# A change to a kernel

A Trainium2 kernel in raw Bass. Each change is traced through the code before it is run; then its result is given, and at the end why.

## The inputs

From the reference program:

~~~python
D_MODEL = 1024
BATCH = 1
SEQ = 512
DEPTH = 2
HEAD_DIM = 64
FOX_HEADS = 6
DIFF_HEADS = 4
DIFF_QK_DIM = 32
DIFF_V_DIM = 64
DSA_HEADS = 6
DSA_KV_DIM = 64
IDX_HEADS = 4
IDX_DIM = 64
DSA_TOPK = 256
ROPE_THETA = 500000.0
ROPE_FRACTION = 4
Q_BLOCK = 128
NORM_EPS = 1e-6
FFN_HIDDEN = -(-8 * D_MODEL // (3 * 256)) * 256
MIX_WIDTH = FOX_HEADS * HEAD_DIM + DIFF_HEADS * DIFF_V_DIM + DSA_HEADS * HEAD_DIM
SPLIT_SIZES = (
    FOX_HEADS * HEAD_DIM,
    FOX_HEADS * HEAD_DIM,
    FOX_HEADS * HEAD_DIM,
    FOX_HEADS,
    DIFF_HEADS * 2 * DIFF_QK_DIM,
    DIFF_HEADS * 2 * DIFF_QK_DIM,
    DIFF_HEADS * DIFF_V_DIM,
    DSA_HEADS * HEAD_DIM,
    DSA_KV_DIM,
    DSA_KV_DIM,
    IDX_HEADS * IDX_DIM,
    IDX_DIM,
    IDX_HEADS,
)
IN_WIDTH = sum(SPLIT_SIZES)
GRID_W = 64
CTX_LEN = 256
ROPE_THETA_2 = 10000.0
A_HEADS = 8
A_KV_HEADS = 2
A_WINDOW = 128
A_BLOCK = 128
B_HEADS = 8
B_Q_LORA = 384
B_KV_LORA = 256
B_NOPE = 64
B_ROPE = 32
B_V = 64
B_BLOCK = 128
def setup_inputs(seed=0):
    out = dict(first_inputs(seed))
    for name, value in second_inputs(seed + 1).items():
        if name != "x":
            out[name + "_2"] = value
    return out
def setup_inputs(seed=0):
    import zlib
    import numpy as np
    out = dict(_drawn_inputs(seed))
    spreads = {}
    factors = {'attn_norm': 4.018,
     'fox_qn': 8.0,
     'fox_kn': 8.0,
     'diff_qn': 8.0,
     'diff_kn': 8.0,
     'diff_lk1': 4.837,
     'diff_lq2': 2.741,
     'diff_subln': 8.0,
     'dsa_qn': 8.0,
     'dsa_kn': 8.0,
     'ffn_norm': 4.813,
     'ctx_2': 3.185,
     'ada_b_2': 8.0,
     'norm_g_2': 8.0,
     'a_sink_2': 8.0,
     'b_q_norm_g_2': 8.0,
     'b_w_uq_2': 5.306,
     'b_kv_norm_g_2': 8.0,
     'c_rpb_2': 8.0}
    for name, (base, spread) in spreads.items():
        noise = np.random.default_rng([zlib.crc32(name.encode()), seed]).standard_normal(out[name].shape)
        drawn = base * np.exp(spread * noise) if base else spread * noise
        out[name] = __import__('jax').numpy.asarray(drawn.astype(out[name].dtype))
    for name, factor in factors.items():
        out[name] = (out[name] * factor).astype(out[name].dtype)
    return out
~~~

## The kernel

This version passes the check below. Parts that the changes do not touch are left out, as marked.

~~~python
from contextlib import ExitStack
import numpy as np
import concourse.bass as bass
from concourse import mybir
F32 = mybir.dt.float32
F32R = mybir.dt.float32r
ALU = mybir.AluOpType
ACT = mybir.ActivationFunctionType
AX = mybir.AxisListType
ds = bass.ds
P = 128
DM = 1024
KD = DM // P
S = 512
# ... lines 15 to 96 left out
class Base(dict):
    def add(self, counts, times=1):
        for k, v in counts.items():
            self[k] = self[k] + v * times
# ... lines 101 to 114 left out
def build_program(nc, I, consts, out):
    ctx = ExitStack()
    with ctx:
# ... lines 118 to 150 left out
        R = X0 + KD * S * 4
# ... lines 152 to 193 left out
        square_sum = at("square_sum", [P, S], F32, R + 126976)
# ... lines 195 to 261 left out
        sig = Signals()
        sig.x_loaded = semaphore("x_loaded")
        sig.x_half0 = semaphore("x_half0")
        sig.x_half1 = semaphore("x_half1")
        sig.consts = semaphore("consts")
        sig.pad_done = semaphore("pad_done")
        sig.pad_store = semaphore("pad_store")
        sig.out_stored = semaphore("out_stored")
        sig.w_high_done = semaphore("w_high_done")
        sig.w_low_done = semaphore("w_low_done")
        sig.w_used = semaphore("w_used")
        sig.bank_done = semaphore("bank_done")
        sig.evac_act = semaphore("evac_act")
        sig.evac_vec = semaphore("evac_vec")
        sig.sq_ready = semaphore("sq_ready")
        sig.sq_added = semaphore("sq_added")
        sig.ctx_copied = semaphore("ctx_copied")
        sig.gate_scaled = semaphore("gate_scaled")
        sig.silu_scaled = semaphore("silu_scaled")
        sig.sum_step = semaphore("sum_step")
        sig.root_ready = semaphore("root_ready")
        sig.inv_ready = semaphore("inv_ready")
        sig.full_ready = semaphore("full_ready")
        sig.part_high = semaphore("part_high")
        sig.part_low = semaphore("part_low")
        sig.ctx_part = semaphore("ctx_part")
        sig.staged_ready = semaphore("staged_ready")
        sig.qk_bank = semaphore("qk_bank")
        sig.qk_ready = semaphore("qk_ready")
        sig.scores_ready = semaphore("scores_ready")
        sig.max_ready = semaphore("max_ready")
        sig.probs_ready = semaphore("probs_ready")
        sig.probs_turned = semaphore("probs_turned")
        sig.turned_ready = semaphore("turned_ready")
        sig.turned_second = semaphore("turned_second")
        sig.sum_inverse = semaphore("sum_inverse")
        sig.o_ready = semaphore("o_ready")
        sig.o_done = semaphore("o_done")
        sig.prep_act = semaphore("prep_act")
        sig.prep_vec = semaphore("prep_vec")
        sig.prep_inverse = semaphore("prep_inverse")
        sig.prep_pool = semaphore("prep_pool")
        sig.prep_pe = semaphore("prep_pe")
        sig.z_store0 = semaphore("z_store0")
        sig.z_store1 = semaphore("z_store1")
        sig.z_load0 = semaphore("z_load0")
        sig.silu_ready = semaphore("silu_ready")
        sig.prod_ready = semaphore("prod_ready")
        sig.bias_load0 = semaphore("bias_load0")
        sig.bias_load1 = semaphore("bias_load1")
        sig.bias_masked = semaphore("bias_masked")
        sig.pool_prep = semaphore("pool_prep")
        sig.mod_ready = semaphore("mod_ready")
        sig.side_landed = semaphore("side_landed")
        sig.ada_landed0 = semaphore("ada_landed0")
        sig.ada_landed1 = semaphore("ada_landed1")
        sig.ada_half = semaphore("ada_half")
        sig.ada_added = semaphore("ada_added")
        sig.ada_done = semaphore("ada_done")
        sig.ada_taken = semaphore("ada_taken")
        sig.cond_ready = semaphore("cond_ready")
        sig.x_turned = semaphore("x_turned")
        sig.x_copied = semaphore("x_copied")
        sig.idx_staged = semaphore("idx_staged")
        sig.idx_turned = semaphore("idx_turned")
        sig.idx_copied = semaphore("idx_copied")
        sig.idx_scores = semaphore("idx_scores")
        sig.idx_relu = semaphore("idx_relu")
        sig.idx_used = semaphore("idx_used")
        sig.combined = semaphore("combined")
        sig.inverse_wide = semaphore("inverse_wide")
        sig.wide_ready = semaphore("wide_ready")
        sig.o_scaled = semaphore("o_scaled")
        sig.fold_ready = semaphore("fold_ready")
        sig.fold_taken = semaphore("fold_taken")
        sig.pair_squared = semaphore("pair_squared")
        sig.pair_summed = semaphore("pair_summed")
        sig.pair_rooted = semaphore("pair_rooted")
        sig.pair_inverse = semaphore("pair_inverse")
        sig.pair_wide = semaphore("pair_wide")
        sig.pair_done = semaphore("pair_done")
        sig.keep_ready = semaphore("keep_ready")
        sig.half_scored = semaphore("half_scored")
        sig.sink_ready = semaphore("sink_ready")
        sig.sink_exp = semaphore("sink_exp")
        sig.rope_staged = semaphore("rope_staged")
        sig.keys_staged = semaphore("keys_staged")
        sig.pair_staged = semaphore("pair_staged")
# ... lines 350 to 500 left out
        class Modulation:
# ... lines 502 to 509 left out
            def multiply(self, e, B, g, half, ch):
# ... lines 511 to 513 left out
                for k in range(4 * half, 4 * half + 4):
                    ch.wait(e)
                    for v in range(2):
# ... lines 517 to 519 left out
                        else:
                            ins = e.scalar_tensor_tensor(out=acc, in0=w, scalar=c, in1=acc, op0=ALU.mult, op1=ALU.add)
# ... lines 522 to 535 left out
            def take(self, e, B, L, g):
# ... lines 537 to 539 left out
                e.tensor_tensor(mod[:].rearrange("p l k v -> p (l k) v")[:, at:at + self.SHARE, :],
                                ps[:, 7, 0:2 * self.SHARE].rearrange("p (k v) -> p k v", v=2),
                                cols[:, VEC_AT["ada_b_2"] + at:VEC_AT["ada_b_2"] + at + self.SHARE].unsqueeze(2).to_broadcast([P, self.SHARE, 2]),
                                ALU.add).then_inc(sig.ada_taken, 1)
# ... lines 544 to 621 left out
        class AddOut(Evac):
# ... lines 623 to 628 left out
            def vector(self, e, B, L, st, i, ch):
                follow, last = Base(B), self.follow and i == st.groups - 1
                follow.add(st.counts)
                for n, m, t0, nt in st.order():
# ... lines 633 to 635 left out
                    if self.gate is None:
                        e.tensor_tensor(x, ps[:, bank, 0:nt], x, ALU.add).then_inc(sig.evac_vec, 1)
                    else:
                        g = mod[:, self.gate, 16 + k, (0 if t0 == 0 else 1):(1 if t0 == 0 else 2)]
                        e.scalar_tensor_tensor(out=x, in0=ps[:, bank, 0:nt], scalar=g, in1=x, op0=ALU.mult, op1=ALU.add).then_inc(sig.evac_vec, 1)
# ... lines 641 to 677 left out
        class GateUp(Product):
# ... lines 679 to 688 left out
            def sync(self, e, B, L, ch):
                for b, i, odd in self.each(B):
# ... lines 691 to 693 left out
                    if i == 0:
                        e.wait_ge(sig.sq_ready, B["sq_ready"])
# ... lines 696 to 718 left out
            def gpsimd(self, e, B, L, ch):
                for b, i, odd in self.each(B):
                    self.evac.gpsimd(e, b, L, self, i, ch)
# ... lines 722 to 764 left out
            def gpsimd(self, e, B, L, st, i, ch):
                for m in range(2):
                    e.wait_ge(sig.silu_ready, B["silu_ready"] + m + 1)
                    e.tensor_tensor(gated[:, m, :], gated[:, m, :], inv_wide[:], ALU.mult).then_inc(sig.silu_scaled, 1)
# ... lines 769 to 776 left out
                    self.need(e, B, st, 2 + m)
                    e.tensor_tensor(gated[:, m, :], ps[:, st.bank(i, 2 + m), :], gated[:, m, :], ALU.mult).then_inc(sig.prod_ready, 1)
                for m in range(2):
                    e.wait_ge(sig.part_high, B["part_high"] + m + 1)
                    e.tensor_tensor(act_lo[:, i * 2 + m, :], gated[:, m, :], act_hi[:, i * 2 + m, :].bitcast(F32),
                                    ALU.subtract).then_inc(sig.part_low, 1)
        class WideProduct(Product):
            def __init__(self, src, kts, hi, lo, evac, paced=0):
                self.mode, self.src, self.kts, self.hi, self.lo, self.evac = "feat", src, kts, hi, lo, evac
                self.tiles, self.spill, self.tokens, self.width, self.all_banks = KD, False, S, DM, KD
                self.paced = paced
                self.pieces, self.next_size, self.groups, self.first_bank = len(kts), 2048, 1, 0
                self.counts = {"piece": self.pieces, "pair": self.pieces // 2, "w_high_done": self.pieces,
                               "w_low_done": self.pieces, "w_used": self.pieces, "bank_done": KD - 1}
                self.counts.update(evac.counts(self))
                self.per = self.counts
                self.first_size = kts[0] * DM
                assert self.pieces % 2 == 0
            def sync(self, e, B, L, ch):
                k = 0
                for j, nk in enumerate(self.kts):
                    load_piece(e, B, j, self.src(L, k, nk), nk, DM)
                    k = k + nk
            def all_cuts(self, e, B, cut):
                for j in range(1, self.pieces):
                    cut(e, B, j, self.kts[j] * DM)
                if self.next_size:
                    cut(e, B, self.pieces, self.next_size)
            def scalar(self, e, B, L, ch):
                self.all_cuts(e, B, cut_high)
            def vector(self, e, B, L, ch):
                self.all_cuts(e, B, cut_low)
                self.evac.vector(e, B, L, self, 0, ch)
            def tensor(self, e, B, L, ch):
                k = 0
                for j, nk in enumerate(self.kts):
                    need_piece(e, B, j)
                    wh = w_high[j % 2][:, 0:nk * DM].rearrange("p (k c) -> p k c", k=nk)
                    wl = w_low[j % 2][:, 0:nk * DM].rearrange("p (k c) -> p k c", k=nk)
                    first, last = j == 0, j == self.pieces - 1
                    for m in range(KD):
                        bank = self.bank(0, m)
                        if first:
                            claim(e, bank)
                        for kk in range(nk):
                            if self.paced and m == 0:
                                e.wait_ge(sig.part_low, B["part_low"] - self.paced + k + kk + 1)
                            mm = three(e, ps[:, bank, :], wh[:, kk, m * P:(m + 1) * P], wl[:, kk, m * P:(m + 1) * P],
                                       self.hi[:, k + kk, :], self.lo[:, k + kk, :], "w", first and kk == 0, last and kk == nk - 1)
                        if last:
                            release(bank, B, self.evac.taken(self, m))
                            if m < KD - 1:
                                mm.then_inc(sig.bank_done, 1)
                    mm.then_inc(sig.w_used, 1)
                    k = k + nk
        class Gained(Stage):
            chase = True
            late = ("sq_ready", "sq_added", "part_high", "part_low")
            def __init__(self, L, name, squares_, size, opens=False):
                self.opens = opens
                self.gain = lambda k: cols[:, VEC_AT[name] + L * KD + k:VEC_AT[name] + L * KD + k + 1]
                self.squares_, self.size = squares_, size
                self.counts = {"part_high": KD, "part_low": KD, "sq_ready": KD, "sq_added": KD - 1}
            def scalar(self, e, B, L, ch):
                def square(k):
                    if k >= 3:
                        e.wait_ge(sig.sq_added, B["sq_added"] + k - 2)
                    dst = square_sum[:] if k == 0 else self.squares_[:, k % 2, :]
                    e.activation(dst, x_t[:, k, :], ACT.Square).then_inc(sig.sq_ready, 1)
                for k in range(KD):
                    e.wait_ge(sig.evac_vec, B["evac_vec"] - KD + k + 1)
                    e.activation(h1_hi[:, k, :], x_t[:, k, :], ACT.Copy, scale=self.gain(k)).then_inc(sig.part_high, 1)
                    if k < KD - 2:
                        square(k)
                    if self.opens and k == 3:
                        cut_high(e, B, 0, self.size)
                cut_high(e, B, 1, self.size)
                square(KD - 2)
                square(KD - 1)
            def cut_chunk(self, e, B, k):
# ... lines 857 to 870 stand in the diff
                for t in range(NT):
                    mm = e.matmul(ps[:, 7, t:t + 1], square_sum[:, t * P:(t + 1) * P], ones[:, 0:1], start=True, stop=True)
                mm.then_inc(sig.sum_step, 1)
            def sum_wide(self, e, B):
                claim(e, 7)
                e.wait_ge(sig.sq_added, B["sq_added"])
                e.matmul(ps[:, 7, :], ones[:], square_sum[:], start=True, stop=True).then_inc(sig.sum_step, 1)
                release(7, B, ("root_ready", 1))
            def root(self, e, B, dst, src):
                e.wait_ge(sig.sum_step, B["sum_step"] + 1)
                e.activation(dst, src, ACT.Sqrt, scale=1.0 / DM, bias=eps_col[:, 0:1]).then_inc(sig.root_ready, 1)
            def root_rows(self, e, B):
                self.root(e, B, inv_rows[:], ps[:, 7, 0:NT])
            def root_wide(self, e, B):
                self.root(e, B, inv_wide[:], ps[:, 7, :])
            def invert(self, e, B, t):
                e.wait_ge(sig.root_ready, B["root_ready"] + 1)
                e.reciprocal(t, t).then_inc(sig.inv_ready, 1)
                e.wait_ge(sig.inv_ready, B["inv_ready"] + 1)
            def invert_rows(self, e, B):
                self.invert(e, B, inv_rows[:])
            def invert_wide(self, e, B):
                self.invert(e, B, inv_wide[:])
        class Norm(Stage):
            def __init__(self, ns, chunks, spans, hi, lo, groups=(KD,), chase=False):
                self.chase = chase
                self.ns, self.chunks, self.spans, self.hi, self.lo, self.groups = ns, chunks, spans, hi, lo, groups
                self.group_of = [g for g, n in enumerate(groups) for _ in range(n)]
                c, s = len(chunks), len(spans)
                self.counts = {"sq_ready": c, "sum_step": c, "root_ready": 1, "inv_ready": 1, "full_ready": c,
                               "part_high": c, "part_low": c}
            def scalar(self, e, B, L, ch):
                ns = self.ns
                for n, k in enumerate(self.chunks):
                    if n >= 2:
                        e.wait_ge(sig.sum_step, B["sum_step"] + n - 1)
                    if self.chase:
                        e.wait_ge(sig.evac_vec, B["evac_vec"] - KD + n + 1)
                    for si, (src, nt, t0, gain, shift) in enumerate(self.spans):
                        ins = e.activation(ns.sq[:, n % 2, t0:t0 + nt], src[:, k, :] if src.shape[1] > 1 else src[:, 0, :], ACT.Square)
                    ins.then_inc(sig.sq_ready, 1)
                e.wait_ge(sig.sum_step, B["sum_step"] + len(self.chunks))
                for g, size in enumerate(self.groups):
                    for si, (src, nt, t0, gain, shift) in enumerate(self.spans):
                        ins = e.activation(ns.root[:, g, t0:t0 + nt], ps[:, 2 * g + si, 0:nt], ACT.Sqrt, scale=1.0 / (size * P),
                                           bias=eps_col[:, 0:1])
                ins.then_inc(sig.root_ready, 1)
                T = sum(s[1] for s in self.spans)
                for n, k in enumerate(self.chunks):
                    e.wait_ge(sig.full_ready, B["full_ready"] + n + 1)
                    e.activation(self.hi[:, n, 0:T], ns.full[:, n % 2, 0:T], ACT.Copy).then_inc(sig.part_high, 1)
            def tensor(self, e, B, L, ch):
                for n, g in enumerate(self.group_of):
                    e.wait_ge(sig.sq_ready, B["sq_ready"] + n + 1)
                    first, last = g not in self.group_of[:n], g not in self.group_of[n + 1:]
                    for si, (src, nt, t0, gain, shift) in enumerate(self.spans):
                        mm = e.matmul(ps[:, 2 * g + si, 0:nt], ones[:], self.ns.sq[:, n % 2, t0:t0 + nt], start=first, stop=last)
                    mm.then_inc(sig.sum_step, 1)
            def vector(self, e, B, L, ch):
                ns = self.ns
                T = sum(s[1] for s in self.spans)
                e.wait_ge(sig.root_ready, B["root_ready"] + 1)
                G = len(self.groups)
                e.reciprocal(ns.inv[:, 0:G, 0:T], ns.root[:, 0:G, 0:T]).then_inc(sig.inv_ready, 1)
                e.wait_ge(sig.inv_ready, B["inv_ready"] + 1)
                def full(n):
                    k = self.chunks[n]
                    if n >= 2:
                        e.wait_ge(sig.part_low, B["part_low"] + n - 1)
                    for src, nt, t0, gain, shift in self.spans:
                        ins = e.scalar_tensor_tensor(out=ns.full[:, n % 2, t0:t0 + nt], in0=src[:, k, :], scalar=gain(L, k),
                                                     in1=ns.inv[:, self.group_of[n], t0:t0 + nt], op0=ALU.mult, op1=ALU.mult)
                        if shift:
                            ch.step(ins)
                    if self.spans[0][4]:
                        ch.wait(e)
                        for src, nt, t0, gain, shift in self.spans:
                            ins = e.tensor_scalar(ns.full[:, n % 2, t0:t0 + nt], ns.full[:, n % 2, t0:t0 + nt],
                                                  shift(L, k), None, ALU.add)
                    ins.then_inc(sig.full_ready, 1)
# ... lines 951 to 977 left out
        class WidePairs(Stage):
# ... lines 979 to 1195 left out
            def vector(self, e, B, L, ch):
                def maxima(s):
# ... lines 1198 to 1216 left out
                    for m in range(2):
# ... lines 1218 to 1221 left out
                        ch.step(e.tensor_tensor_reduce(a, a, bias, 1.0, seed2[:, c], ALU.add, ALU.max, max2[:, c]))
                        ch.wait(e)
                        e.tensor_scalar(neg_max2[:, c], max2[:, c], -1.0, None, ALU.mult).then_inc(sig.max_ready, 1)
                def sink_in(u):
# ... lines 1226 to 1228 left out
                    e.tensor_tensor(view(sink_part), view(neg_max2), bc(sink[:, x.head:x.head + 2].unsqueeze(1), [P, len(x.tiles), 2]),
                                    ALU.add).then_inc(sig.sink_ready, 1)
                def invert(u):
                    a, b = 2 * self.first[u], 2 * self.final[u] + 2
                    e.wait_ge(sig.probs_ready, B["probs_ready"] + self.final[u] + 1)
                    if self.units[u].kind == "window":
                        e.wait_ge(sig.sink_exp, B["sink_exp"] + u + 1)
                        ch.step(e.tensor_tensor(sums2[:, a:b], sums2[:, a:b], sink_part[:, a:b], ALU.add))
# ... lines 1237 to 1258 left out
                        w, i = (y.rearrange("p (r c) -> p r c", c=64) for y in (w, i))
                    e.tensor_tensor(w, i, z, ALU.mult).then_inc(sig.wide_ready, 1)
                if not self.grid:
                    for kv in range(2):
                        key = qkv_a[:, :, 512 + 64 * kv:576 + 64 * kv]
                        e.tensor_copy(key_stage[kv][:].rearrange("p t (c w) -> p t c w", c=2),
                                      bc(key.unsqueeze(2), [P, NA, 2, 64])).then_inc(sig.keys_staged, 1)
                for s in range(-1, self.N + 1):
                    if s - 1 in self.ends:
                        gate_wide(self.ends[s - 1])
                    if s in self.ends:
                        invert(self.ends[s])
                    if s + 1 < self.N:
                        maxima(s + 1)
                    if s + 1 in self.ends and self.units[self.ends[s + 1]].kind == "window":
                        sink_in(self.ends[s + 1])
                    if 0 <= s < self.N:
                        copy_probs(s)
            def gpsimd(self, e, B, L, ch):
                if not self.grid:
                    e.tensor_copy(kvx[:, :, :, 128:160], bc(k_rope.unsqueeze(2), [P, NA, BH, 32])).then_inc(sig.rope_staged, 1)
                else:
                    e.wait_ge(sig.bias_load1, B["bias_load1"] + 64)
                    mask_bias(e, 1)
                for u, x in enumerate(self.units):
                    e.wait_ge(sig.wide_ready, B["wide_ready"] + u + 1)
                    e.wait_ge(sig.o_done, B["o_done"] + u + 1)
                    e.tensor_tensor(self.o_all[:, x.chunk, x.t0:x.t0 + x.cols], o_raw2[:, 0:x.cols], wide2[:, 0:x.cols], ALU.mult).then_inc(sig.o_scaled, 1)
                    p = u + 2
                    if self.grid and p < self.U:
                        name = f"bias_load{p % 2}"
                        e.wait_ge(sems[name], B[name] + 64 * (p // 2 + p % 2))
                        mask_bias(e, p)
        def mask_bias(e, p):
            b = bias2[p % 2][:, :, 1:15, :]
            cm = con[:, CONST_AT["colmask"][0]:CONST_AT["colmask"][1]].unsqueeze(1).unsqueeze(1).to_broadcast([P, 2, 14, 64])
            e.tensor_tensor(b, b, cm, ALU.add).then_inc(sig.bias_masked, 1)
        class BiasAhead(Stage):
            counts = {"bias_load0": 64, "bias_masked": 1}
            aside = True
            def scalar(self, e, B, L, ch):
                for m in range(2):
                    for half in range(2):
                        e.dma_start(bias2[0][64 * half:64 * half + 64, m, 1:15, :], bias_source(m, half)).then_inc(sig.bias_load0, 16)
            def gpsimd(self, e, B, L, ch):
                e.wait_ge(sig.bias_load0, B["bias_load0"] + 64)
                mask_bias(e, 0)
        VEC_ROWS = [("attn_norm", 16), ("ffn_norm", 16), ("norm_g_2", 16), ("final_g_2", 8), ("b_q_norm_g_2", 3),
                    ("b_kv_norm_g_2", 2), ("c_2", 8), ("c_ctx_2", 8), ("ada_b_2", 48)]
        VEC_AT, n = {}, 0
        for name, w in VEC_ROWS:
            VEC_AT[name] = n
            n += w
        FIRST, LOADS = 3 + len(VEC_ROWS), 1 + len(ROWS) + 1
        class Start(Stage):
            counts = {"x_loaded": 16 * FIRST, "x_half0": 16, "x_half1": 16, "consts": 16 * LOADS, "x_turned": 9, "x_copied": 1,
                      "cond_ready": 2, "pool_prep": 2, "pad_store": 16, "pad_done": 16, "w_high_done": 1, "w_low_done": 1, "evac_vec": KD,
                      "prep_vec": 1}
            late = tuple(counts)
            def __init__(self, follow):
                self.follow = follow
            def sync(self, e, B, L, ch):
                first = layers[0][1]
                for half in range(2):
                    src = I["x"][0][:, 512 * half:512 * half + 512].rearrange("(t p) d -> p t d", p=P)
                    e.dma_start(x_rows[:, 0:NT, 512 * half:512 * half + 512], src).then_inc(sems[f"x_half{half}"], 16)
                    first.load(e, B, 0, 0, half)
                e.dma_start(con[:, P:], consts[:, P:]).then_inc(sig.consts, 16)
                for name, w in ROWS:
                    lo, hi = ROW_AT[name]
                    src = bass.AP(I[name].tensor, 0, [[0, P], [w, DEPTH], [1, w]])
                    e.dma_start(rows[:, :, lo:hi], src).then_inc(sig.consts, 16)
                e.dma_start(sink[:], bass.AP(I["a_sink_2"].tensor, 0, [[0, P], [1, 8]])).then_inc(sig.consts, 16)
            def gpsimd(self, e, B, L, ch):
                e.memset(pad_rows[:], 0.0).then_inc(sig.pool_prep, 1)
                e.memset(ones[:], 1.0).then_inc(sig.pool_prep, 1)
                e.wait_ge(sig.pool_prep, B["pool_prep"] + 2)
                e.dma_start(pad_rows[:, 0:15, 48:79], I["c_rpb_2"][0]).then_inc(sig.pad_done, 16)
                e.wait_ge(sig.pad_done, B["pad_done"] + 16)
                e.dma_start(pad_dram, pad_rows[:]).then_inc(sig.pad_store, 16)
                e.wait_ge(sig.pad_store, B["pad_store"] + 16)
            def tensor(self, e, B, L, ch):
                e.wait_ge(sig.x_loaded, B["x_loaded"] + 16 * FIRST)
                e.transpose(ps[:, 0, 0:127], vecs[:], ident[0:127, 0:127]).then_inc(sig.x_turned, 1)
                for k in range(KD):
                    bank = (k + 1) % 8
                    if k % 4 == 0:
                        e.wait_ge(sems[f"x_half{k // 4}"], B[f"x_half{k // 4}"] + 16)
                    if k == 7:
                        e.wait_ge(sig.x_copied, B["x_copied"] + 1)
                    for t in range(NT):
                        mm = e.transpose(ps[:, bank, t * P:(t + 1) * P], x_rows[:, t, k * P:(k + 1) * P], ident)
                    mm.then_inc(sig.x_turned, 1)
                    release(bank, B, ("evac_vec", k + 1))
            def vector(self, e, B, L, ch):
                follow = Base(B)
                follow.add(self.counts)
                e.memset(eps_col[:], EPS).then_inc(sig.prep_vec, 1)
                e.wait_ge(sig.x_turned, B["x_turned"] + 1)
                e.tensor_copy(cols[:], ps[:, 0, 0:127]).then_inc(sig.x_copied, 1)
                for k in range(KD):
                    e.wait_ge(sig.x_turned, B["x_turned"] + k + 2)
                    e.tensor_copy(x_t[:, k, :], ps[:, (k + 1) % 8, :]).then_inc(sig.evac_vec, 1)
                    if k:
                        self.follow.cut_chunk(e, follow, k - 1)
                    if k == 4:
                        cut_low(e, B, 0, 2048)
                self.follow.cut_chunk(e, follow, KD - 1)
                self.follow.cut_piece(e, follow)
                e.wait_ge(sig.consts, B["consts"] + 16 * LOADS)
                for name, scale in (("fox_qn", 0.125), ("dsa_qn", 0.125), ("diff_qn", 32 ** -0.5)):
                    lo, hi = ROW_AT[name]
                    ch.step(e.tensor_scalar(rows[:, :, lo:hi], rows[:, :, lo:hi], scale, None, ALU.mult))
                ch.step(e.tensor_tensor(sub_col[:], cols[:, 125:127], cst("sub_scale"), ALU.mult))
                ch.step(e.tensor_copy(ident_r[:], ident))
                ch.step(e.tensor_copy(band_r[:, 0:P], cst("before")))
                ch.step(e.tensor_copy(band_r[:, P:3 * P], cst("causal")[:, 256:512]))
            def scalar(self, e, B, L, ch):
                e.dma_start(con[:, 0:P], consts[:, 0:P]).then_inc(sig.x_loaded, 16)
                for name, w in VEC_ROWS:
                    src = I[name]
                    flat = src.rearrange("a b -> (a b)") if len(src.shape) == 2 else src
                    e.dma_start(vecs[VEC_AT[name]:VEC_AT[name] + w, :], flat.rearrange("(k p) -> k p", p=P)).then_inc(sig.x_loaded, 16)
                for half in range(2):
                    e.dma_start(vecs[125:127, 64 * half:64 * half + 64], I["diff_subln"]).then_inc(sig.x_loaded, 16)
                e.wait_ge(sig.x_copied, B["x_copied"] + 1)
                for v, name in enumerate(("c_2", "c_ctx_2")):
                    a = VEC_AT[name]
                    e.activation(cond[:, :, v], cols[:, a:a + 8], ACT.Silu).then_inc(sig.cond_ready, 1)
        def bc(a, shape):
            return a.to_broadcast(shape)
        def rotate(e, ch, x1, x2, c, s, tmps):
            a, b, c2, d = tmps
            ch.wait(e)
            ch.step(e.tensor_tensor(a, x1, c, ALU.mult))
            ch.step(e.tensor_tensor(b, x2, s, ALU.mult))
            ch.step(e.tensor_tensor(c2, x2, c, ALU.mult))
            ch.step(e.tensor_tensor(d, x1, s, ALU.mult))
            ch.wait(e)
            ch.step(e.tensor_tensor(x1, a, b, ALU.subtract))
            return e.tensor_tensor(x2, c2, d, ALU.add)
        NORMS = [(FQ, 12, 64, 0), (DQ, 16, 32, 12), (SQ_, 7, 64, 28)]
        SQ_AT = {FQ: 0, DQ: 768, SQ_: 1280}
        class Heads(Stage):
            counts = {"prep_act": 6, "prep_vec": 4, "prep_pe": 1, "prep_inverse": 1, "prep_pool": 1}
            def scalar(self, e, B, L, ch):
                for c, h, w, _ in NORMS:
                    e.activation(squares[:, :, SQ_AT[c]:SQ_AT[c] + h * w], proj[:, :, c:c + h * w], ACT.Square).then_inc(sig.prep_act, 1)
                e.wait_ge(sig.prep_vec, B["prep_vec"] + 1)
                ch.step(e.activation(lam[:, 2:4], lam[:, 0:2], ACT.Exp))
                ch.step(e.activation(small[:, 468:492], small[:, 444:468], ACT.Exp, scale=-1.0))
                ch.wait(e)
                e.activation(small[:, 492:516], small[:, 468:492], ACT.Ln, bias=ones[:, 0:1]).then_inc(sig.prep_act, 1)
                e.wait_ge(sig.prep_vec, B["prep_vec"] + 2)
                ss, rt = (small[:, a:a + 140].rearrange("p (t g) -> p t g", t=NT) for a in (0, 140))
                for c, h, w, g in NORMS:
                    ins = e.activation(rt[:, :, g:g + h], ss[:, :, g:g + h], ACT.Sqrt, scale=1.0 / w, bias=eps_col[:, 0:1])
                    if c != SQ_:
                        ch.step(ins)
                ins.then_inc(sig.prep_act, 1)
                e.wait_ge(sig.prep_pe, B["prep_pe"] + 1)
                e.activation(gate_t[:], ps[0:70, 0, :], ACT.Copy, scale=-1.0).then_inc(sig.prep_act, 1)
            def vector(self, e, B, L, ch):
                ch.step(e.tensor_copy(rows_l[:].unsqueeze(1), rows[:, ds(L, 1), :]))
                ch.wait(e)
                def row(name):
                    lo, hi = ROW_AT[name]
                    return rows_l[:, lo:hi]
                f = proj[:, :, FF:FF + FH]
                zf, az, lg, mn = (small[:, a:a + 24].rearrange("p (t h) -> p t h", t=NT) for a in (420, 444, 492, 516))
                lf = small[:, 640:920].rearrange("p (t c) -> p t c", t=NT)
                ch.step(e.memset(small[:, 640:920], 0.0))
                ch.step(e.tensor_tensor(zf, f, bc(row("fox_fb").unsqueeze(1), [P, NT, FH]), ALU.add))
                ch.step(e.tensor_tensor_reduce(small[:, 588:620], row("diff_lq1"), row("diff_lk1"), 1.0, 0.0, ALU.mult, ALU.add, lam[:, 0:1]))
                ch.wait(e)
                ch.step(e.tensor_tensor_reduce(small[:, 588:620], row("diff_lq2"), row("diff_lk2"), 1.0, 0.0, ALU.mult, ALU.add, lam[:, 1:2]))
                ch.step(e.tensor_scalar(mn, zf, 0.0, None, ALU.min))
                e.scalar_tensor_tensor(out=az, in0=zf, scalar=-1.0, in1=zf, op0=ALU.mult, op1=ALU.max).then_inc(sig.prep_vec, 1)
                ss, inv = (small[:, a:a + 140].rearrange("p (t g) -> p t g", t=NT) for a in (0, 280))
                for n, (c, h, w, g) in enumerate(NORMS):
                    e.wait_ge(sig.prep_act, B["prep_act"] + n + 1)
                    s4 = squares[:, :, SQ_AT[c]:SQ_AT[c] + h * w].rearrange("p t (h w) -> p t h w", h=h)
                    ins = e.reduce_sum(ss[:, :, g:g + h], s4, AX.X)
                    if c != SQ_:
                        ch.step(ins)
                ins.then_inc(sig.prep_vec, 1)
                e.wait_ge(sig.prep_act, B["prep_act"] + 4)
                ch.wait(e)
                ch.step(e.tensor_tensor(lf[:, :, 0:FH], mn, lg, ALU.subtract))
                e.tensor_tensor(lf[:, :, 64:64 + FH], mn, lg, ALU.subtract).then_inc(sig.prep_vec, 1)
                ch.step(e.tensor_tensor(gate_sel[:].rearrange("p (h w) -> p h w", h=FH), bc(ident[0:70, 0:FH].unsqueeze(2), [70, FH, P]),
                                        bc(ident[0:70, 64:64 + FH].unsqueeze(2), [70, FH, P]), ALU.add))
                ch.step(e.tensor_tensor(lam[:, 4:5], lam[:, 3:4], lam[:, 2:3], ALU.subtract))
# ... lines 1452 to 1478 left out
            def gpsimd(self, e, B, L, ch):
                c, h, w, g = NORMS[1]
                x = proj[:, :, c:c + h * w].rearrange("p t (h w) -> p t h w", h=h)
                inv = small[:, 280:420].rearrange("p (t g) -> p t g", t=NT)[:, :, g:g + h]
                e.wait_ge(sig.prep_inverse, B["prep_inverse"] + 1)
                alone(e)
                ch.step(e.tensor_tensor(x, x, bc(inv.unsqueeze(3), [P, NT, h, w]), ALU.mult))
                ch.wait(e)
                alone(e)
                for n, name in enumerate(("diff_qn", "diff_kn")):
                    lo, hi = ROW_AT[name]
                    y = x[:, :, 8 * n:8 * n + 8, :]
                    ins = e.tensor_tensor(y, y, bc(rows_l[:, lo:hi].unsqueeze(1).unsqueeze(1), [P, NT, 8, w]), ALU.mult)
                    if n == 0:
                        ch.step(ins)
                ins.then_inc(sig.prep_pool, 1)
# ... lines 1495 to 1502 left out
        class Index(Stage):
# ... lines 1504 to 1526 left out
            def gpsimd(self, e, B, L, ch):
                k = proj[:, :, IK:IK + 64]
                e.tensor_copy(idx_keys[:].rearrange("p t (c w) -> p t c w", c=2),
                              k.unsqueeze(2).to_broadcast([P, NT, 2, 64])).then_inc(sig.idx_staged, 1)
# ... lines 1531 to 1540 left out
            def vector(self, e, B, L, ch):
                causal = cst("causal")
                ch.step(e.tensor_copy(keep_mask[:, 0, 0:P], causal[:, 384:512]))
                for n, (t, h) in enumerate(self.order):
# ... lines 1545 to 1550 left out
                    add = causal[:, 512 - w:512] if h == 0 else sc
                    e.scalar_tensor_tensor(out=sc, in0=relu_s[:, n % 2, 0:w], scalar=proj[:, t, IW + h:IW + h + 1],
                                               in1=add, op0=ALU.mult, op1=ALU.add).then_inc(sig.idx_used, 1)
# ... lines 1554 to 1832 left out
            def gpsimd(self, e, B, L, ch):
                def spread(dst, src):
                    return e.tensor_copy(dst[:].rearrange("p t (m d) -> p (t m) d", m=2), bc(src.unsqueeze(2), [P, 2 * NT, 64]))
                key = proj[:, :, SK:SK + 64]
                e.tensor_copy(keys_twice[:].rearrange("p t (c w) -> p t c w", c=2),
                              bc(key.unsqueeze(2), [P, NT, 2, 64])).then_inc(sig.keys_staged, 1)
                for u, x in enumerate(self.units):
                    e.wait_ge(sig.sum_inverse, B["sum_inverse"] + u + 1)
                    if u >= 2:
                        e.wait_ge(sig.inverse_wide, B["inverse_wide"] + u - 1)
                    if u == 9:
                        e.wait_ge(sig.pair_wide, B["pair_wide"] + 2)
                    spread(inv_stage[u % 2], sums_inv[:, 2 * NT * u:2 * NT * (u + 1)]).then_inc(sig.staged_ready, 1)
                    if x.kind == "diff" and x.n == 2 or x.kind == "dsa" and x.n == 0:
                        c = 0 if x.kind == "diff" else 1
                        e.wait_ge(sig.fold_taken, B["fold_taken"] + 2 * (c + 1))
                        e.tensor_tensor(o_diff_sq[:, c, :], o_diff[:, c, :], o_diff[:, c, :], ALU.mult).then_inc(sig.pair_squared, 1)
                    if u == 8:
                        e.wait_ge(sig.pair_inverse, B["pair_inverse"] + 1)
                        e.wait_ge(sig.inverse_wide, B["inverse_wide"] + 9)
                        for c in range(2):
                            spread(inv_stage[c], pair_inv[:, 8 * c:8 * c + 8]).then_inc(sig.pair_staged, 1)
                    e.wait_ge(sig.wide_ready, B["wide_ready"] + u + 1)
                    e.wait_ge(sig.o_done, B["o_done"] + u + 1)
                    dst = wide1[u % 2][:] if x.kind == "diff" else o_all1[:, x.chunk, :]
                    e.tensor_tensor(dst, o_raw1[u % 2][:], wide1[u % 2][:], ALU.mult).then_inc(sig.o_scaled, 1)
# ... lines 1859 to 1891 left out
        class ModNorm(Stage):
            chase = True
            late = ("part_high", "part_low", "full_ready", "sq_ready", "sq_added")
            def __init__(self, l, sum_bank, wide_banks, context=None):
# ... lines 1896 to 1899 left out
                self.counts = {"sq_ready": self.nv * KD, "sq_added": self.nv * (KD - 1), "sum_step": 1, "root_ready": 1, "inv_ready": 1,
# ... lines 1901 to 1907 left out
            def cut_chunk(self, e, B, k):
                for src, nt, t0, v in self.summed if k else ():
                    e.wait_ge(sig.sq_ready, B["sq_ready"] + self.nv * k + v + 1)
                    if k > 1:
                        e.wait_ge(sig.sq_added, B["sq_added"] + self.nv * (k - 2) + v + 1)
                    total = mod_sum[:, t0:t0 + nt]
                    e.tensor_tensor(total, total, self.squared(k, t0, nt), ALU.add).then_inc(sig.sq_added, 1)
            def cut_piece(self, e, B):
                pass
            def scalar(self, e, B, L, ch):
                if not self.context:
                    e.activation(stat[:, 0:1], eps_col[:, 0:1], ACT.Sqrt)
                for k in range(KD):
                    for src, nt, t0, v in self.summed:
                        e.wait_ge(sig.evac_vec, B["evac_vec"] + self.nv * (k - KD) + v + 1)
                        if k >= 3:
                            e.wait_ge(sig.sq_added, B["sq_added"] + self.nv * (k - 3) + v + 1)
                        e.activation(self.squared(k, t0, nt), src[:, k, :], ACT.Square).then_inc(sig.sq_ready, 1)
                if self.context:
                    earlier = Base(B)
                    earlier.add(self.context.counts, -1)
# ... lines 1929 to 1940 left out
            def tensor(self, e, B, L, ch):
                claim(e, self.sum_bank)
                e.wait_ge(sig.sq_added, B["sq_added"] + self.nv * (KD - 1))
# ... lines 1944 to 1954 left out
            def vector(self, e, B, L, ch):
# ... lines 1956 to 1971 left out
                def low(k):
                    e.wait_ge(sig.part_high, B["part_high"] + k + 1)
                    for src, nt, t0, v in self.halves:
                        ins = e.scalar_tensor_tensor(out=h2_lo[:, k, t0:t0 + nt], in0=mod_full[:, k % 2, t0:t0 + nt], scalar=self.shift(k, v),
                                                     in1=h2_hi[:, k, t0:t0 + nt].bitcast(F32), op0=ALU.add, op1=ALU.subtract)
# ... lines 1977 to 1986 left out
        class ModGain(Stage):
# ... lines 1988 to 1990 left out
            def vector(self, e, B, L, ch):
# ... lines 1992 to 1995 left out
                e.scalar_tensor_tensor(out=m, in0=m, scalar=1.0, in1=bc(g, [P, DEPTH, KD, 2]), op0=ALU.add, op1=ALU.mult).then_inc(sig.mod_ready, 1)
# ... lines 1997 to 2009 left out
        class Finish(Norm):
            def __init__(self, ns):
                g = VEC_AT["final_g_2"]
                super().__init__(ns, list(range(KD)), [(x_t, S, 0, lambda L, k: cols[:, g + k:g + k + 1], None)], None, None, chase=True)
                self.counts = {"sq_ready": KD, "sum_step": KD, "root_ready": 1, "inv_ready": 1, "full_ready": KD,
                               "x_turned": NT, "x_copied": NT, "out_stored": 16 * NT}
            def scalar(self, e, B, L, ch):
                for k in range(KD):
# ... lines 2018 to 2020 left out
                    e.activation(self.ns.sq[:, k % 2, 0:S], x_t[:, k, :], ACT.Square).then_inc(sig.sq_ready, 1)
# ... lines 2022 to 2076 left out
        def from_in(mode, c0, width, evac, w="ab_in_w_2", **kw):
# ... lines 2078 to 2183 left out
        def enter(e, B, before, but=()):
            for n in sorted({n for s in before for n, v in s.counts.items() if v and n not in STREAM + but}):
                e.wait_ge(sems[n], B[n])
        def run(e, engine, ch, barrier=True):
# ... lines 2188 to 2191 left out
            B.update({"bias_load0": 0, "bias_load1": 0, "z_load0": 0, "pad_done": 0, "pad_store": 0, "piece": 0, "pair": 0, "w_high_done": 0, "w_low_done": 2, "w_used": 2})
            def play(e, B, L, stages, before):
                for s in stages:
# ... lines 2195 to 2207 left out
                    B.add(s.counts)
# ... lines 2209 to 2224 left out
        SIGNALS = {
            "sync": ["consts", "x_half0", "x_half1", "side_landed", "ada_landed0", "ada_landed1", "out_stored"],
            "scalar": ["x_loaded", "turned_second", "o_done", "sq_ready", "root_ready", "part_high", "qk_ready", "probs_ready", "prep_act", "z_store0",
# ... lines 2228 to 2232 left out
            "gpsimd": ["sq_added", "silu_scaled", "idx_staged", "prep_pool", "staged_ready", "bias_masked", "pool_prep", "o_scaled", "pair_squared", "pair_staged", "rope_staged"],
# ... lines 2234 to 2272 left out
~~~

## The check

Each version is built for the chip and then run in the instruction-level simulator with its race detector on. The run must end, and the outputs must be finite and agree with the reference within bounds. A version can fail by a data race, a semaphore race, a deadlock, NaN or inf, wrong values, a read of memory that it has not written, or a refusal by the build. The simulator fills memory that was never written with NaN and refuses most reads of bytes that still belong to an earlier tile.

## Change 1, to the kernel above

~~~diff
--- before.py
+++ after.py
@@ -857,14 +857,17 @@
                 e.wait_ge(sig.part_high, B["part_high"] + k + 1)
                 e.scalar_tensor_tensor(out=h1_lo[:, k, :], in0=x_t[:, k, :], scalar=self.gain(k), in1=h1_hi[:, k, :].bitcast(F32),
                                        op0=ALU.mult, op1=ALU.subtract).then_inc(sig.part_low, 1)
+                if 1 < k < KD - 1:
+                    self.add(e, B, k - 1)
+            def add(self, e, B, k):
+                e.wait_ge(sig.sq_ready, B["sq_ready"] + k + 1)
+                if k > 1:
+                    e.wait_ge(sig.sq_added, B["sq_added"] + k - 1)
+                e.tensor_tensor(square_sum[:], square_sum[:], self.squares_[:, k % 2, :], ALU.add).then_inc(sig.sq_added, 1)
             def cut_piece(self, e, B):
                 cut_low(e, B, 1, self.size)
-            def gpsimd(self, e, B, L, ch):
-                for k in range(1, KD):
-                    e.wait_ge(sig.sq_ready, B["sq_ready"] + k + 1)
-                    if k > 1:
-                        e.wait_ge(sig.sq_added, B["sq_added"] + k - 1)
-                    e.tensor_tensor(square_sum[:], square_sum[:], self.squares_[:, k % 2, :], ALU.add).then_inc(sig.sq_added, 1)
+                for k in (KD - 2, KD - 1):
+                    self.add(e, B, k)
             def sum_rows(self, e, B):
                 claim(e, 7)
                 e.wait_ge(sig.sq_added, B["sq_added"])
~~~

### Trace

1. The hunk has three parts, all inside `class Gained`.
 - `cut_chunk` gains a call `self.add(e, B, k - 1)` when `1 < k < KD - 1`. It touches `square_sum`, `squares_[k % 2]`, `sq_ready` and `sq_added`.
 - A new method `add` holds the old loop body: wait `sq_ready`, wait `sq_added` for k > 1, one `tensor_tensor`, one increment of `sq_added`.
 - The `gpsimd` method goes, and `cut_piece` gains `add` for k = 6 and 7 after `cut_low(e, B, 1, self.size)`.
 No buffer, shape, bank or semaphore is new.

2. Which engine runs the adds now? `Start.vector` calls `self.follow.cut_chunk(e, follow, k - 1)` and `self.follow.cut_piece(e, follow)` with the vector engine. `AddOut.vector` builds the same kind of `follow` base. So the adds move from gpsimd to vector. Both inputs and the output are fp32 SBUF of [128, 512], all starting at partition 0. The VectorE page of the Trainium skill describes a hang for two SBUF inputs in different start quadrants, and that does not arise. The operands are legal.

3. Is the number of adds still `KD - 1` = 7? `cut_chunk(0)` and `cut_chunk(1)` add nothing. `cut_chunk(2)` gives add 1, `cut_chunk(3)` add 2, `cut_chunk(4)` add 3, `cut_chunk(5)` add 4, `cut_chunk(6)` add 5. `cut_chunk(7)` fails the bound. `cut_piece` gives adds 6 and 7. That makes seven in ascending order, matching `"sq_added": KD - 1`.

4. Are the bases right when the adds run early? In `Start`, `follow = Base(B)` and `follow.add(self.counts)` give the base at the entry of the stage that follows. `Start.counts` has no `sq_ready` or `sq_added`, so both keep their values. In `AddOut`, `follow.add(st.counts)` does the same. `cut_chunk` already reads `B["part_high"]` from this base, against increments that scalar makes from its own. The same base holds for `sq_ready`.

5. Can the interleaving deadlock? Write base 0 for every count. Scalar issues part_high(0), square 0, part_high(1), square 1, part_high(2), square 2, part_high(3), square 3, and so on. `square(k)` for k >= 3 waits `sq_added >= k - 2`.
 - First trips: vector `cut_chunk(2)` waits `part_high >= 3`, writes the low part, then add 1 waits `sq_ready >= 2`. Square 1 stands before part_high(2) on scalar, so the wait is met.
 - Square 3 waits `sq_added >= 1`, which add 1 supplies. Add 1 needs nothing later than part_high(2).
 - Middle: `cut_chunk(4)` waits `part_high >= 5`. Scalar gets there after square 3 only. Add 3 waits `sq_ready >= 4` and `sq_added >= 2`; add 2 came in `cut_chunk(3)`. Square 5 then waits `sq_added >= 3` and is met.
 - `cut_chunk(6)`: add 5 waits `sq_ready >= 6`, met by square 5, issued before part_high(6).
 No cycle forms there.

6. Does the evacuation that feeds scalar stay ahead? Scalar waits `evac_vec` of chunk k before part_high(k). In `Start.vector`, the copy of chunk k precedes `cut_chunk(k - 1)`, which contains add k - 2. That add needs square k - 2, which needs only chunks up to k - 2 and add k - 4. So vector always gets on to the next copy. The matching placement in `AddOut` is in lines left out; even with `cut_chunk(k)` straight after chunk k, add k - 1 needs only chunk k - 1's square.

7. Does `cut_high(e, B, 0, self.size)` at `k == 3` create a cycle with the opening stage? Scalar reaches it after square 3, which needs add 1. Vector does add 1 in `cut_chunk(2)`, at its k = 3 trip. Vector's `cut_low(e, B, 0, 2048)` comes at its k = 4 trip, after add 2, which needs square 2. Scalar is not held by vector at that point, so both proceed.

8. The last trips: scalar issues part_high(6) and part_high(7), then `cut_high(e, B, 1, self.size)`, then square 6 and square 7. Would an add 6 placed in `cut_chunk(7)` matter? The bound excludes it. Vector runs `cut_chunk(7)`, then `cut_low` for piece 1, then add 6. `cut_low` follows a `cut_high` that precedes both last squares, and `cut_high` is not behind them. Square 6 waits `sq_added >= 4`, square 7 waits `sq_added >= 5`; adds 4 and 5 are from chunks 5 and 6. Add 6 waits `sq_ready >= 7`, add 7 waits `>= 8` and `sq_added >= 6`. All are supplied. Tensor's `sum_rows` and `sum_wide` wait for the complete total, and neither add 6 nor add 7 needs tensor.

9. Are the data accesses ordered? Square k overwrites the slot of square k - 2 once `sq_added >= k - 2`, meaning add k - 2 has completed. Consecutive adds read and write `square_sum` on vector; the VectorE page says its DRAIN does not make a same-engine read-after-write safe. The wait `sq_added >= k - 1` stands before each add from 2 on, and add 1 waits for squares 0 and 1. Closed.

10. Vector may act before its own entry to `Gained`. Could it touch memory still in use by the preceding stage? Its first access to `square_sum` follows scalar's square 0 into the same bytes through `sq_ready`, and each slot read follows scalar's write. Whatever had to finish before scalar's write is therefore finished before the add.

11. What left with the gpsimd block? Only `sq_ready` and `sq_added` waits on that queue. `GateUp`'s gpsimd evacuation starts with `silu_ready`, and `Index.gpsimd` has no wait of its own and rests on the stage entry; the code of `play` is left out. `enter` waits on counts of earlier stages, and `Gained.counts` is unchanged.

12. Semaphore ownership: `SIGNALS` still lists `sq_added` under `"gpsimd"`, and the code using the table is left out. `ModNorm.cut_chunk` already increments this semaphore from vector, so vector increments of it are not new. In place of two engines whose adds increment it there is now one, so no wait can be met by the increment of a rival engine's add. How the list is used is not shown, and this remains the residual doubt.

13. Weighing: counts, bases, slot reuse and progress all close. The riskiest new access is add 6 in `cut_piece`, reading slot 0 after square 6; it is closed by `e.wait_ge(sig.sq_ready, B["sq_ready"] + k + 1)` together with scalar's cut of piece 1 preceding that square. The forecast is a pass, with the unseen use of `SIGNALS` as the main risk.

Verdict before the run: it passes the check (chance of passing: 84 in 100).

### Result

The version failed with a data race.

~~~text
RaceCondition: Single-core race (core 0)
READ(ones_56) without proper synchronization with prior op WRITE(ones_56) which is Pool instruction #7, but this READ is only synchronized with Pool instructions through #5.
Prior Instruction I-20653 :  PL Memset out=[dt.float32@ones_56_set:[[128, 128], [1, 128]]] mode=Const constant=1065353216  update:S[pool_prep]++1
Current Instruction I-7908 :  PE Matmult wait:S[sq_added]>=8 out=[dt.float32@ps_set+3584:[[4096, 128], [1, 1]]] in=[dt.float32@ones_56_set:[[128, 128], [1, 1]], dt.float32@square_sum_116_set:[[512, 128], [1, 128]]] start_tensor_calc=True stop_tensor_calc=True tile_size=(128, 128) tile_position=(0, 0) 
~~~

## Trying a fix

The message has PE's one-column `sum_rows` matmul reading `ones` after `sq_added>=8`, while Pool's memset, instruction #7, is unordered: PE is synchronized with Pool only through #5. Formerly Pool itself raised `sq_added`, after both `Start.gpsimd` memsets and its `pad_store` wait, so that count also proved this set-up finished. Removing `Gained.gpsimd` and raising `sq_added` from vector broke the chain. `Start.tensor` and `Start.vector` never wait for `pool_prep`. The repair tried here orders the first add after Pool's set-up. Add 1 runs in `cut_chunk(2)`, on the k = 3 trip, so `Start.vector` waits there for both memsets. A PE wait would mend `ones` alone; the padding store lost the same guarantee, so vector also waits for `pad_store`, covering later readers and reused bytes.

~~~diff
--- before.py
+++ after.py
@@ -1363,4 +1363,7 @@
                     e.wait_ge(sig.x_turned, B["x_turned"] + k + 2)
                     e.tensor_copy(x_t[:, k, :], ps[:, (k + 1) % 8, :]).then_inc(sig.evac_vec, 1)
+                    if k == 3:
+                        e.wait_ge(sig.pool_prep, B["pool_prep"] + 2)
+                        e.wait_ge(sig.pad_store, B["pad_store"] + 16)
                     if k:
                         self.follow.cut_chunk(e, follow, k - 1)
~~~

Both waits precede add 1, so every `sq_added` count that PE or scalar takes again follows Pool's memsets and the completed padding store. Pool's set-up waits for nothing from vector, so no cycle forms, and both bases are those of `Start.gpsimd`. The remaining risks are unseen: how `SIGNALS` treats `sq_added`, and a later Pool access that relied on the removed `sq_ready` waits. These weigh less than the restored order. Chance of passing: 80 in 100.

The patched version passed the check.

The run confirms that the reported race is gone and that no other fault shows in the simulator; the patched version was not run on a chip. The patch cures the fault and keeps the adds on vector. It gives up an overlap: vector's copies of chunks 4 to 7 now stand behind Pool's padding store. The `pad_store` wait was not tested alone, and the later readers and reused bytes that it is meant to cover rest on left-out lines.

## Why change 1 failed

The overview page of the Trainium skill says that the engines run in parallel and synchronize only through semaphores. A count therefore also vouches for the work that the engine raising it had completed or waited for before. Before the change, that engine was Pool, whose own queue held the setup of `ones` ahead of the adds. The order is really absent; whether PE would ever overtake the early memset on a chip is not run and remains unclear.

The trace in hindsight. Step 11 went wrong: "Only `sq_ready` and `sq_added` waits on that queue." It listed the waits inside the removed block, but not what its increments carried from Pool's earlier work in `Start.gpsimd`.

Step 8 passed over `sum_rows` by checking only that the total is complete. The matmul's other operand, `ones[:, 0:1]`, was never traced to its writer. Reading `Start.tensor` and `Start.vector` beside it would have shown waits on `x_loaded`, `x_half0`, `x_half1`, `x_turned`, `x_copied` and `consts`, but none on `pool_prep`.

Step 9 ordered `square_sum` and `squares_` only, and step 12 asked only whether increments rival each other and how the `SIGNALS` list is used. Step 13 named the unseen use of `SIGNALS` as the main risk and add 6 as the riskiest access, when the fault lay in the untraced read of `ones`; the patched version passes with `SIGNALS` untouched. The counts of seven adds and the progress argument stand.

To carry over. When a semaphore's increments move to another engine, list the earlier accesses by the old engine that its waiters, and the instructions after them, relied on, and check for each whether another chain of waits covers it.
